# A change to a kernel

A Trainium2 kernel in raw Bass. Each change is traced through the code before it is run; then its result is given, and at the end why.

## The inputs

From the reference program:

~~~python
D_MODEL = 1024
BATCH = 1
SEQ = 512
DEPTH = 2
DEC_BATCH = 8
DEC_SEQ = 4
PAST_LEN = 2048
PAGE_SIZE = 128
N_MIXERS = 2
N_ATTN_LAYERS = (DEPTH + 1) // 2
N_CONV_LAYERS = DEPTH // 2
HEAD_DIM = 64
N_HEADS = D_MODEL // HEAD_DIM
N_KV_HEADS = 4
GQA_GROUP = N_HEADS // N_KV_HEADS
WINDOW = 128
BLOCK = WINDOW
WIN_BUF = min(WINDOW, PAST_LEN)
CONV_WIDTH = 31
D_CONV = D_MODEL
N_GROUPS = 4
EXPERTS_PER_GROUP = 8
N_EXPERTS = N_GROUPS * EXPERTS_PER_GROUP
TOP_K_IN_GROUP = 2
D_EXPERT = D_MODEL // 4
EPS = 1e-6
NEG_INF = -1e30
kernel_name = 'hybrid_swa_sink_conformer_hmoe_step'
_drawn_inputs = setup_inputs
def setup_inputs(seed: int = 0) -> dict:
    key = jax.random.key(seed)
    ks = jax.random.split(key, 32)
    f32 = jnp.float32
    def nrm(k, shape, scale):
        return jax.random.normal(k, shape, f32) * scale
    qkv_out = (N_HEADS + 2 * N_KV_HEADS) * HEAD_DIM
    return {
        'x_prompt': nrm(ks[0], (BATCH, SEQ, D_MODEL), 1.0),
        'x_sample': nrm(ks[1], (DEC_BATCH, DEC_SEQ, D_MODEL), 1.0),
        'cache_k': nrm(ks[2], (N_ATTN_LAYERS, DEC_BATCH, WIN_BUF, N_KV_HEADS, HEAD_DIM), 1.0),
        'cache_v': nrm(ks[3], (N_ATTN_LAYERS, DEC_BATCH, WIN_BUF, N_KV_HEADS, HEAD_DIM), 1.0),
        'state_conv': nrm(ks[4], (N_CONV_LAYERS, DEC_BATCH, CONV_WIDTH - 1, D_CONV), 1.0),
        'w_qkv': nrm(ks[5], (N_ATTN_LAYERS, D_MODEL, qkv_out), D_MODEL ** -0.5),
        'w_o': nrm(ks[6], (N_ATTN_LAYERS, N_HEADS * HEAD_DIM, D_MODEL), (N_HEADS * HEAD_DIM) ** -0.5),
        'attn_sinks': nrm(ks[7], (N_ATTN_LAYERS, N_HEADS), 0.5),
        'w_pw1': nrm(ks[8], (N_CONV_LAYERS, D_MODEL, 2 * D_CONV), D_MODEL ** -0.5),
        'b_pw1': nrm(ks[9], (N_CONV_LAYERS, 2 * D_CONV), 0.02),
        'w_dw': nrm(ks[10], (N_CONV_LAYERS, CONV_WIDTH, D_CONV), CONV_WIDTH ** -0.5),
        'b_dw': nrm(ks[11], (N_CONV_LAYERS, D_CONV), 0.02),
        'conv_ln_g': 1.0 + nrm(ks[12], (N_CONV_LAYERS, D_CONV), 0.02),
        'conv_ln_b': nrm(ks[13], (N_CONV_LAYERS, D_CONV), 0.02),
        'w_pw2': nrm(ks[14], (N_CONV_LAYERS, D_CONV, D_MODEL), D_CONV ** -0.5),
        'b_pw2': nrm(ks[15], (N_CONV_LAYERS, D_MODEL), 0.02),
        'norm_mix_g': 1.0 + nrm(ks[16], (DEPTH, D_MODEL), 0.02),
        'norm_ffn_g': 1.0 + nrm(ks[17], (DEPTH, D_MODEL), 0.02),
        'w_group_router': nrm(ks[18], (DEPTH, D_MODEL, N_GROUPS), D_MODEL ** -0.5),
        'b_group_router': nrm(ks[19], (DEPTH, N_GROUPS), 0.01),
        'w_expert_router': nrm(ks[20], (DEPTH, D_MODEL, N_EXPERTS), D_MODEL ** -0.5),
        'b_expert_router': nrm(ks[21], (DEPTH, N_EXPERTS), 0.01),
        'w_gate': nrm(ks[22], (DEPTH, N_EXPERTS, D_MODEL, D_EXPERT), D_MODEL ** -0.5),
        'w_up': nrm(ks[23], (DEPTH, N_EXPERTS, D_MODEL, D_EXPERT), D_MODEL ** -0.5),
        'w_down': nrm(ks[24], (DEPTH, N_EXPERTS, D_EXPERT, D_MODEL), D_EXPERT ** -0.5),
        'final_norm_g': 1.0 + nrm(ks[25], (D_MODEL,), 0.02),
    }
def setup_inputs(seed=0):
    import zlib
    import numpy as np
    out = dict(_drawn_inputs(seed))
    spreads = {}
    factors = {}
    for name, (base, spread) in spreads.items():
        noise = np.random.default_rng([zlib.crc32(name.encode()), seed]).standard_normal(out[name].shape)
        drawn = base * np.exp(spread * noise) if base else spread * noise
        out[name] = jnp.asarray(drawn.astype(out[name].dtype))
    for name, factor in factors.items():
        out[name] = (out[name] * factor).astype(out[name].dtype)
    return out
~~~

## The kernel

This version passes the check below. Parts that the changes do not touch are left out, as marked.

~~~python
from contextlib import ExitStack
import numpy as np
import concourse.bass as bass
from concourse import mybir
from concourse.alu_op_type import AluOpType as ALU
F32 = mybir.dt.float32
F32R = mybir.dt.float32r
I32 = mybir.dt.int32
U32 = mybir.dt.uint32
ACT = mybir.ActivationFunctionType
AX_X = mybir.AxisListType.X
ds = bass.ds
P = 128
D = 1024
KT = D // P
NP, NB, NQ = 512, 8, 4
NS = NB * NQ
T = NP + NS
TH = T // 2
NT = 5
# ... lines 21 to 26 left out
UW = HIST + NP + NB * SEG
NG, EG, NE = 4, 8, 32
NR = NG + NE
# ... lines 30 to 38 left out
V_MIX, V_FFN, V_BA, V_BG, V_BDW, V_LNG, V_LNB, V_BPW2, V_DW = 0, 2, 4, 5, 6, 7, 8, 9, 10
NV = V_DW + CW
PE_TAPS = 3
ACT_TAPS = 8
END_TAPS = 10
def rows_of(t):
    return P if t < 4 else NS
class Steps:
    def __init__(self, eng, sem, start=0):
        self.eng, self.sem, self.start, self.n = eng, sem, start, 0
    def wait_before_last(self):
        self.eng.wait_ge(self.sem, self.start + self.n - 1)
    def done(self, ins):
        ins.then_inc(self.sem, 1)
        self.n += 1
    def wait(self):
        self.eng.wait_ge(self.sem, self.start + self.n)
    def link(self, ins):
        self.done(ins)
        self.wait()
# ... lines 59 to 63 left out
def hybrid_step(nc, x_prompt, x_sample, cache_k, cache_v, state_conv, w_qkv, w_o, attn_sinks,
# ... lines 65 to 72 left out
    def sem(name):
        in_use.append(nc.alloc_semaphore(name))
        return in_use[-1]
# ... lines 76 to 79 left out
    with ctx:
        ps = ctx.enter_context(nc.psum_tensor("ps", [P, 8, 512], F32))
        x_T = sb("x_T", [P, KT, T])
        at = {}
        at["h_T"] = nc.sbuf_base
        h_T = sb("h_T", [P, KT, T])
# ... lines 86 to 91 left out
        areaB = sb("areaB", [P, KT * UW])
# ... lines 93 to 95 left out
        ident = sb("ident", [P, P])
        ones = sb("ones", [P, P])
        before = sb("before", [P, P])
        slot_no = sb("slot_no", [P, P])
        chan = sb("chan", [P, KT, NV])
        w_route = sb("w_route", [P, KT, NG + NE])
        small = sb("small", [P, 160])
# ... lines 103 to 128 left out
        NK = WIN + NS
        s_bias = scratch[:, 6144:6144 + NB * NK].rearrange("p (b s) -> p b s", b=NB)
        s_q_new = scratch[:, 7424:7424 + KT * NS].rearrange("p (b k t) -> p b k t", b=NB, k=KT)
        s_pick, s_sink_col, s_row = scratch[0:H, 7680:7808], small[0:H, 32:33], small[:, 34:36]
        s_sink8 = small[:, 36:37]
        half = lambda a: a.rearrange("p (c t) -> p c t", c=2)
# ... lines 135 to 138 left out
        ring_down = lambda s: ring[:, s, 4096:6144].rearrange("p (k n) -> p k n", n=D)
        columns_landed = {}
        def columns(w, at):
            return w.rearrange("(k p) n -> p k n", p=P)[:, :, ds(at, P)]
        def first_columns(sp, name, w, at):
            columns_landed[name] = [nc.alloc_semaphore(f"{name}_weights_landed{s}") for s in range(2)]
            for s in range(2):
# ... lines 146 to 152 stand in the diff
        def load_down(sp, l, e, s):
            sp.dma_start(ring_down(s), w_down[l, e].rearrange("(k p) n -> p k n", p=P)).then_inc(down_landed[l][s], 16)
        w_v = areaB[:, 4352:6400].rearrange("p (k n) -> p k n", k=KT)
        qk_landed, v_landed = [sem(f"qk_weights_landed{s}") for s in range(2)], sem("v_weights_landed")
        w_q = w_qkv[0][:, 0:1024].rearrange("(k p) (m a i c) -> m a i p k c", p=P, m=2, a=2, i=G4)
        def load_queries(sp, j):
            for a in range(2):
                sp.dma_start(wring[:, j % 2, :, a * DH:(a + 1) * DH], w_q[j // 4, a, j % 4]).then_inc(qk_landed[j % 2], 16)
        def load_stage():
            x_in = areaS[:, :].rearrange("p (t d) -> p t d", t=NT)
            vals = areaA[0:NV, 0:D]
# ... lines 164 to 166 left out
            turned = sem("x_turned")
            copied = sem("x_copied")
            with nc.Block() as block:
                @block.sync
                def _(sp):
                    for t in range(NT):
                        src = x_prompt2[t * P:(t + 1) * P, :] if t < 4 else x_sample2
                        sp.dma_start(x_in[0:rows_of(t), t, :], src).then_inc(landed[t], 16)
# ... lines 175 to 183 left out
                def _(gp):
# ... lines 185 to 190 left out
                    c.wait()
# ... lines 192 to 196 left out
                def _(pe):
# ... lines 198 to 201 left out
                    mm.then_inc(turned, 1)
                    for t in range(NT):
# ... lines 204 to 210 left out
                        mm.then_inc(turned, 1)
                @block.vector
                def _(v):
                    v.wait_ge(turned, 1)
                    v.tensor_copy(chan[:, :, :].rearrange("p k n -> p (k n)"), ps[:, 7, 0:KT * NV]).then_inc(copied, 1)
                    for t in range(NT):
                        r, b = rows_of(t), 2 * (t % 3)
                        v.wait_ge(turned, t + 2)
                        v.tensor_copy(x_T[:, :, t * P:t * P + r],
                                      ps[:, b:b + 2, :].rearrange("p b (k t) -> p (b k) t", t=P)[:, :, 0:r]).then_inc(copied, 1)
        std, rstd = areaS[:, 0:T], areaS[:, T:2 * T]
        def norm_stage(name):
            sq = areaS[:, 2 * T:4 * T].rearrange("p (b t) -> p b t", b=2)
            squared, used, rooted = sem(name + "_squared"), sem(name + "_used"), sem(name + "_rooted")
            with nc.Block() as block:
                @block.scalar
                def _(act):
                    for k in range(KT):
                        if k >= 2:
                            act.wait_ge(used, k - 1)
                        nc.scalar.activation(sq[:, k % 2, :], x_T[:, k, :], ACT.Square).then_inc(squared, 1)
                    act.wait_ge(used, KT)
                    nc.scalar.activation(half(std), ps[:, 0:2, 0:TH], ACT.Sqrt, scale=1.0 / D,
                                         bias=eps_col).then_inc(rooted, 1)
                    act.wait_ge(rooted, 1)
# ... lines 236 to 243 left out
        def scale_rows(v, gain, inverted, scaled, between=None):
            v.reciprocal(rstd, std).then_inc(inverted, 1)
            if between is not None:
                between()
            v.wait_ge(inverted, 1)
            for k in range(KT):
                v.scalar_tensor_tensor(h_T[:, k, :], x_T[:, k, :], chan[:, k, gain:gain + 1], rstd,
                                       ALU.mult, ALU.mult).then_inc(scaled, 1)
# ... lines 252 to 259 left out
        class Columns:
# ... lines 261 to 266 left out
            def high(self, act, s, n):
                act.wait_ge(self.landed[s], self.step * n + self.step)
                after(act, self.projected[s], n)
                nc.scalar.activation(self.w[:, s, 0], wring[:, s], ACT.Copy).then_inc(self.high_ready[s], 1)
# ... lines 271 to 273 left out
            def x_high(self, source, k):
                nc.scalar.activation(self.x[0][:, k, :], source[:, k, :], ACT.Copy).then_inc(self.x_high_ready, 1)
# ... lines 276 to 289 left out
        def qkv_stage():
            cols = Columns("qk", w_halves_C, qkv_operand, qk_landed, 32)
            projected = cols.projected
            kept = [sem(f"qk_kept{s}") for s in range(2)]
            v_projected, v_kept = sem("v_projected"), sem("v_kept")
            inverted, scaled = sem("mix0_inverted"), sem("mix0_scaled")
# ... lines 296 to 426 left out
        def prompt_attention_stage():
# ... lines 428 to 443 left out
            turned = ps[:, 4:6, :].rearrange("p c (h s) -> p (c h) s", s=P)
# ... lines 445 to 452 left out
            with nc.Block() as block:
# ... lines 454 to 542 left out
                def _(act):
                    def exps(n, g):
# ... lines 545 to 548 left out
                        for j in range(G4):
                            h = G4 * g + j
                            e = nc.scalar.activation(probs[:, g % 2, j, keys], probs[:, g % 2, j, keys], ACT.Exp,
                                                     bias=nbias[:, h:h + 1], scale=0.125,
# ... lines 553 to 575 left out
                def _(v):
# ... lines 577 to 580 left out
                    def tops(n, g):
# ... lines 582 to 593 left out
                        v.tensor_scalar(nbias[:, hs], top[:, hs], -0.125, None, ALU.mult).then_inc(topped, 1)
# ... lines 595 to 600 left out
                    def keep_out(n):
                        v.wait_ge(o_turned, n + 1)
                        v.tensor_copy(o_T[:, :, ds(n * P, P)], turned).then_inc(o_kept, 1)
                    def attend(n, first, last):
# ... lines 605 to 619 left out
                        v.reciprocal(inv, total).then_inc(norm_step, 1)
# ... lines 621 to 627 left out
                        v.tensor_tensor(o_blk.rearrange("p (h d) -> p h d", h=H), mix.rearrange("p (h d) -> p h d", h=H),
                                        inv.unsqueeze(2).to_broadcast([P, H, DH]),
                                        ALU.mult).then_inc(normed, 1)
# ... lines 631 to 633 left out
        def sample_attention_stage():
# ... lines 635 to 643 left out
            turned, kept, mixed = sem("sample_turned"), sem("sample_kept"), sem("sample_mixed")
# ... lines 645 to 648 left out
            with nc.Block() as block:
# ... lines 650 to 665 left out
                def _(pe):
# ... lines 667 to 678 left out
                    mm.then_inc(turned, 1)
# ... lines 680 to 683 left out
                    pe.wait_ge(kept, 2)
# ... lines 685 to 699 left out
                def _(act):
                    act.wait_ge(shifted, 2)
                    nc.scalar.activation(probs, probs, ACT.Exp, scale=0.125).then_inc(exped, 1)
                    nc.scalar.activation(gap, gap, ACT.Exp, scale=0.125).then_inc(exped, 1)
                    act.wait_ge(turned, 1)
                    nc.scalar.activation(p_T.rearrange("p b r -> p (b r)"), ps[:, 0:2, :].rearrange("p c n -> p (c n)"),
                                         ACT.Copy).then_inc(kept, 1)
                @block.vector
                def _(v):
# ... lines 709 to 713 left out
                    s.wait()
                    s.link(v.tensor_reduce(top, probs, AX_X, ALU.max))
                    s.link(v.tensor_scalar(top, top, s_sink8, None, ALU.max))
                    v.tensor_tensor(probs, probs, top.unsqueeze(2).to_broadcast([P, NB, NK]), ALU.subtract).then_inc(shifted, 1)
                    v.tensor_scalar(gap, top, -1.0, s_sink8, ALU.mult, ALU.add).then_inc(shifted, 1)
# ... lines 719 to 722 left out
                    v.tensor_tensor(probs, probs, inv.unsqueeze(2).to_broadcast([P, NB, NK]), ALU.mult).then_inc(ready, 1)
                    v.wait_ge(turned, 1)
                    v.tensor_copy(pn_T.rearrange("p b r -> p (b r)"), ps[0:NS, 2:4, :].rearrange("p c n -> p (c n)")).then_inc(kept, 1)
                    v.wait_ge(k_turned, 1)
                    v.tensor_copy(k_out, ps[:, 5, 0:256]).then_inc(k_kept, 1)
                    v.tensor_copy(ks_out, ps[0:NS, 5, 256:512]).then_inc(k_kept, 1)
# ... lines 729 to 733 left out
                    for g in range(HKV):
                        for a in range(2):
                            first = 32 * g + 16 * (g // 2) + NQ * a
                            for i in range(2):
                                src = spread[DH * a:DH * a + DH, :, first + 8 * i:first + 8 * i + NQ]
                                dst = o_T[DH * a:DH * a + DH, 2 * g + i, NP:T].rearrange("p (b t) -> p b t", t=NQ)
                                v.tensor_copy(dst, src).then_inc(o_kept, 1)
                    v.wait_ge(o_kept, 16)
        ln_std = areaS[:, 2048 + 2 * T:2048 + 3 * T]
        def project_back_stage(name, w, w_halves, operand, norm, offset, l, rows_stored, stores):
            sq = areaB[:, 0:2 * T].rearrange("p (b t) -> p b t", b=2)
            gateup_landed[l] = [sem(f"gateup_landed{l}{s}") for s in range(RING)]
            down_landed[l] = [sem(f"down_landed{l}{s}") for s in range(RING)]
            cols = Columns(name, w_halves, back_operand, columns_landed[name], 16)
# ... lines 748 to 761 stand in the diff
                            sp.dma_start(wring[:, s], columns(w, (2 * n + s) * P)).then_inc(cols.landed[s], 16)
                    for s in range(RING):
                        load_gateup(sp, l, s, s)
                        load_down(sp, l, s, s)
                    sp.wait_ge(rows_stored, 16 * stores)
                @block.gpsimd
# ... lines 768 to 771 left out
                def _(pe):
                    def sums(k, s, first, last):
                        pe.wait_ge(squared, k + 1)
                        for c in range(2):
                            mm = pe.matmul(ps[:, 4 + c, 0:TH], ones[:, :], sq[:, s, c * TH:(c + 1) * TH],
# ... lines 777 to 791 left out
                def _(v):
                    if norm:
                        v.reciprocal(ln_std, ln_std).then_inc(inverted, 1)
                    if norm:
                        v.wait_ge(inverted, 1)
                    for k in range(KT):
                        if norm:
                            v.tensor_tensor(operand[:, k, :], operand[:, k, :], ln_std, ALU.mult).then_inc(scaled, 1)
                        if k < 2:
                            cols.low(v, k, 0)
                    def add(n, last):
                        for s in range(2):
                            v.wait_ge(cols.projected[s], n + 1)
                            xs = half(x_T[:, ds(2 * n + s, 1), :].rearrange("p k t -> p (k t)"))
                            off = 0.0 if offset is None else \
                                chan[:, ds(2 * n + s, 1), offset:offset + 1].rearrange("p k n -> p (k n)")
                            v.scalar_tensor_tensor(xs, ps[:, 2 * s:2 * s + 2, 0:TH], off, xs,
                                                   ALU.add, ALU.add).then_inc(added[s], 1)
                            if not last:
# ... lines 811 to 816 stand in the diff
                    for s in range(2):
                        cols.high(act, s, 0)
                    for k in range(KT):
                        if norm:
                            act.wait_ge(scaled, k + 1)
                            nc.scalar.activation(operand[:, k, :], operand[:, k, :], ACT.Silu,
                                                 scale=chan[:, k, V_LNG:V_LNG + 1], bias=chan[:, k, V_LNB:V_LNB + 1]).then_inc(out, 1)
                            act.wait_ge(out, k + 1)
                        cols.x_high(operand, k)
                    def square(n, first, last):
                        for s in range(2):
# ... lines 828 to 832 left out
                            nc.scalar.activation(sq[:, s, :], x_T[:, ds(2 * n + s, 1), :].rearrange("p k t -> p (k t)"),
# ... lines 834 to 838 left out
        def conv_stage():
# ... lines 840 to 847 left out
            inverted, scaled = sem("mix1_inverted"), sem("mix1_scaled")
# ... lines 849 to 865 left out
            with nc.Block() as block:
                @block.sync
                def _(sp):
                    sp.dma_start(conv_sample[0, :, 0:HIST - NQ], state_conv[0, :, NQ:HIST]).then_inc(stored, 16)
                    with sp.Fori(1, KT) as k:
# ... lines 871 to 873 left out
                        sp.dma_start(wring[:, 1], columns(w, k * P + D)).then_inc(landed[1], 16)
                    sp.wait_ge(stored, 16)
                @block.tensor
                def _(pe):
# ... lines 878 to 883 left out
                    def value(k, ready=None):
                        pe.wait_ge(landed[0], 16 * k + 16)
                        after(pe, u_done, 2 * k)
                        matmul_block(pe, 0, h_T, ready).then_inc(val_done, 1)
                    def gate(k):
                        pe.wait_ge(landed[1], 16 * k + 16)
                        after(pe, sig_done, k)
                        matmul_block(pe, 1, h_T).then_inc(gate_done, 1)
# ... lines 892 to 933 left out
                def _(act):
                    def diags(k, b):
                        for j in range(PE_TAPS):
                            d = nc.scalar.activation(diag[:, b, j, :], ident[:, :], ACT.Copy,
                                                     scale=chan[:, ds(k, 1), V_DW + j:V_DW + j + 1].rearrange("p k n -> p (k n)"))
                        d.then_inc(diag_ready, 1)
                    def sigmoid(k):
                        act.wait_ge(gate_done, k + 1)
                        after(act, u_done, 2 * k)
                        nc.scalar.activation(half(sig), ps[:, 2:4, 0:TH], ACT.Sigmoid,
                                             bias=chan[:, ds(k, 1), V_BG:V_BG + 1].rearrange("p k n -> p (k n)")).then_inc(sig_done, 1)
                    def multiply(k, first):
                        act.wait_ge(u_done, 2 * k + 2)
                        for m in range(ACT_TAPS):
# ... lines 948 to 951 left out
                            nc.scalar.activation(products[:, m % 4, :], shifted(k, PE_TAPS + m), ACT.Copy,
                                                 scale=col(k, V_DW + PE_TAPS + m)).then_inc(product_ready, 1)
# ... lines 954 to 965 left out
                    for j in range(END_TAPS):
                        at = V_DW + CW - END_TAPS + j
                        nc.scalar.activation(end_diag[:, j, :], ident[:, :], ACT.Copy, scale=chan[:, 7, at:at + 1]).then_inc(end_diag_ready, 1)
                    multiply(7, False)
                @block.vector
                def _(v):
# ... lines 972 to 993 left out
                    def taps(k, b, js, steps, own):
                        for j in js:
                            if j == VEC_FIRST:
                                o = v.tensor_scalar(acc2(b), shifted(k, j), col(k, V_DW + j), None, ALU.mult)
                            else:
                                a = (acc2, acc2 if own else acc)[(j - VEC_FIRST) % 2](b)
                                if own:
                                    steps.wait()
# ... lines 1002 to 1005 left out
                    def conv(k, b, last):
# ... lines 1007 to 1012 left out
                        steps.wait()
# ... lines 1014 to 1058 left out
        def layernorm_stage():
# ... lines 1060 to 1068 left out
            rooted = sem("ln_rooted")
            with nc.Block() as block:
# ... lines 1071 to 1085 left out
                def _(v):
                    v.tensor_copy(fresh_T.rearrange("p k (b t) -> p k b t", b=NB), u_seg[:, :, :, HIST:SEG]).then_inc(fresh_ready, 1)
                    for k in range(KT):
                        v.scalar_tensor_tensor(half(c_T[:, k, :]), ps[:, 0:2, 0:TH], -1.0 / D, half(c_T[:, k, :]),
                                               ALU.mult, ALU.add).then_inc(centred, 1)
                    v.wait_ge(u_turned, 1)
                    v.tensor_copy(tail, ps[0:HIST, 4:6, :].rearrange("p c n -> p (c n)")).then_inc(u_kept, 1)
                    v.tensor_copy(fresh, ps[0:NS, 6:8, :].rearrange("p c n -> p (c n)")).then_inc(u_kept, 1)
# ... lines 1094 to 1101 left out
                def _(act):
# ... lines 1103 to 1108 left out
                    nc.scalar.activation(half(ln_std), ps[:, 2:4, 0:TH], ACT.Sqrt, scale=1.0 / D, bias=eps_col).then_inc(rooted, 1)
                    act.wait_ge(rooted, 1)
# ... lines 1111 to 1115 left out
        logits = part(NT * (NG + NE)).rearrange("p (t e) -> p t e", t=NT)
# ... lines 1117 to 1131 left out
        hid_buf = areaB[:, 3072:3072 + 3 * F].rearrange("p (a f) -> p a f", a=3)
        gated, hid, hid_T = hid_buf[0:CAP, 0], hid_buf[0:CAP, 1], hid_buf[:, 2, 0:2 * CAP].rearrange("p (k r) -> p k r", k=2)
        def make_table(v, steps, match_ready, table_made, n):
# ... lines 1135 to 1138 left out
            number = ps[0:CAP, 3, 256:256 + NE]
            steps.link(v.tensor_scalar(far, number, 0.0, FAR, ALU.is_equal, ALU.mult))
            steps.link(v.scalar_tensor_tensor(pair_of, number, -1.0, far, ALU.add, ALU.add))
            steps.link(v.tensor_scalar(far, pair_of, float(T), -float(T), ALU.is_ge, ALU.mult))
            steps.link(v.tensor_tensor(tok_of, pair_of, far, ALU.add))
        TABLE_STEPS = 4
        def table_matmuls(pe, table_made):
            for c in range(2 * NT):
                mm = pe.matmul(ps[0:CAP, 3, 256:256 + NE], match[:, c, :], tagged[c // NT][:, c % NT, :],
# ... lines 1148 to 1171 stand in the diff
                @block.gpsimd
                def _(gp):
                    gp.iota(pair_no, [[T, 2], [P, NT]], base=1, channel_multiplier=1,
                            allow_small_or_imprecise_dtypes=True).then_inc(filled, 1)
                    gp.iota(g_rev, [[-1, NE]], base=NE, channel_multiplier=0,
                            allow_small_or_imprecise_dtypes=True).then_inc(filled, 1)
# ... lines 1178 to 1199 stand in the diff
                    for t in range(NT):
                        r = rows_of(t)
                        mm = pe.transpose(route_rows[0:r, t, :], logits_T[:, t * P:t * P + r], ident[0:NR, 0:NR])
                    mm.then_inc(logits_done, 1)
                    for t in range(1, NT):
                        turn(t)
                    pe.wait_ge(choice_ready, 1)
                    for t in range(NT):
                        out = rank_cols[:, t * NE:(t + 1) * NE]
                        for u in range(t + 1):
                            pe.matmul(out, (before if u == t else ones)[:, :], taken[:, u, :], start=(u == 0), stop=(u == t))
                    for u in range(NT):
                        mm = pe.matmul(count_cols, ones[:, :], taken[:, u, :], start=(u == 0), stop=(u == NT - 1))
# ... lines 1213 to 1215 left out
                @block.scalar
                def _(act):
                    nc.scalar.activation(half(std), ps[:, 4:6, 0:TH], ACT.Sqrt, scale=1.0 / D, bias=eps_col).then_inc(rooted, 1)
                    def keep(t):
                        r, b = rows_of(t), h_banks[t % 3]
                        act.wait_ge(turned, t + 1)
# ... lines 1222 to 1231 stand in the diff
                    nc.scalar.activation(g_exp, g_exp, ACT.Exp).then_inc(exped, 1)
                    nc.scalar.activation(tie, tie, ACT.Exp).then_inc(exped, 1)
                    keep(4)
                @block.vector
                def _(v):
# ... lines 1237 to 1251 stand in the diff
                    s.link(v.tensor_tensor(g_hot, g_hot, rev(NG), ALU.mult))
                    s.link(v.tensor_reduce(tie, g_hot, AX_X, ALU.max))
                    s.link(v.tensor_tensor(g_hot, g_hot, wide(tie, NG), ALU.is_equal))
                    s.link(v.tensor_tensor(g_exp, group, wide(g_top, NG), ALU.subtract))
                    by_group = lambda a: a.rearrange("p t (g e) -> p (t g) e", g=NG)
                    g_flat = g_hot.rearrange("p t g -> p (t g)").unsqueeze(2).to_broadcast([P, NT * NG, EG])
                    s.link(v.tensor_scalar(by_group(hot), g_flat, -1.0, -LOW, ALU.add, ALU.mult))
                    s.link(v.tensor_copy(taken, expert))
                    s.link(v.tensor_tensor(by_group(taken), by_group(taken), g_flat, ALU.mult))
                    s.link(v.tensor_tensor(taken, taken, hot, ALU.add))
                    for c, top in enumerate((e_top, e_next)):
                        s.link(v.tensor_reduce(top, taken, AX_X, ALU.max))
                        s.link(v.tensor_tensor(hot, taken, wide(top, NE), ALU.is_equal))
                        s.link(v.tensor_tensor(hot, hot, rev(NE), ALU.mult))
                        s.link(v.tensor_reduce(tie, hot, AX_X, ALU.max))
                        s.link(v.tensor_tensor(picked[c], hot, wide(tie, NE), ALU.is_equal))
# ... lines 1268 to 1272 left out
                    s.wait()
# ... lines 1274 to 1297 left out
        def expert_stage(l):
# ... lines 1299 to 1301 left out
            turned, turned_kept = sem(f"rows_turned{l}"), sem(f"rows_T_kept{l}")
# ... lines 1303 to 1359 left out
            with nc.Block() as block:
                @block.sync
                def _(sp):
# ... lines 1363 to 1376 left out
                    sp.wait_ge(down_split, NE - RING)
# ... lines 1378 to 1437 left out
                def _(act):
                    def turned_rows(x):
                        act.wait_ge(turned, x.e + 1)
                        keep_turned(act, x.s).then_inc(turned_kept, 1)
                    def hidden(x):
                        act.wait_ge(hid_turned, x.e + 1)
                        nc.scalar.activation(hid_halves[:, 0], turned_hid_T, ACT.Copy).then_inc(hid_high, 1)
                    def down_high_half(x):
                        act.wait_ge(down_landed[l][x.s], 16 * x.q + 16)
                        after(act, down_done, x.e)
                        nc.scalar.activation(down_halves[:, 0], ring_down(x.s), ACT.Copy).then_inc(down_high, 1)
                    def out(x):
                        act.wait_ge(down_done, x.e + 1)
                        after(act, scattered[x.s], 16 * x.q)
                        nc.scalar.activation(rows_out[0:CAP, x.s, 0:512], ps[0:CAP, 4, :], ACT.Copy).then_inc(out_kept, 1)
# ... lines 1453 to 1468 left out
                def _(v):
                    def out(x):
                        v.wait_ge(down_done, x.e + 1)
                        after(v, scattered[x.s], 16 * x.q)
                        v.tensor_copy(rows_out[0:CAP, x.s, 512:D], ps[0:CAP, 5, :]).then_inc(out_kept, 1)
# ... lines 1474 to 1479 left out
                    def step(x, first, final):
# ... lines 1481 to 1485 left out
                        v.tensor_tensor(hid, gated, ps[0:CAP, 2, F:2 * F], ALU.mult).then_inc(hid_ready, 1)
# ... lines 1487 to 1493 left out
        def overflow_stage(l, turn_rows, gate_and_up, turn_hidden, down, keep_turned, silu_gate, keep_hidden_T,
# ... lines 1495 to 1498 left out
            with nc.Block() as block:
# ... lines 1500 to 1531 left out
                def _(pe):
# ... lines 1533 to 1535 left out
                    def body(e, n, j):
                        pe.wait_ge(o["gathered"], 16 * n + 16)
                        turn_rows(pe, 0).then_inc(o["turned"], 1)
# ... lines 1539 to 1548 left out
                def _(act):
                    def body(e, n, j):
                        act.wait_ge(o["turned"], n + 1)
# ... lines 1552 to 1557 left out
                        nc.scalar.activation(rows_out[0:CAP, 0, 0:512], ps[0:CAP, 4, :], ACT.Copy).then_inc(o["out_kept"], 1)
                    over(act, body)
                @block.vector
                def _(v):
                    def table(j):
                        v.wait_ge(o["idle"], NE * j + 1)
# ... lines 1564 to 1567 left out
                    def body(e, n, j):
                        v.wait_ge(o["silued"], n + 1)
                        v.tensor_tensor(hid, gated, ps[0:CAP, 2, F:2 * F], ALU.mult).then_inc(o["hid_ready"], 1)
                        v.wait_ge(o["down_done"], n + 1)
                        v.tensor_copy(rows_out[0:CAP, 0, 512:D], ps[0:CAP, 5, :]).then_inc(o["out_kept"], 1)
                    over(v, body, table)
        def combine_stage(l):
            final = l == 1
            flat = ring[:, :, :].rearrange("p s n -> p (s n)")
            pairs = flat[:, 0:NT * 2 * D].rearrange("p (t c n) -> p t c n", t=NT, c=2)
# ... lines 1578 to 1584 stand in the diff
                by_choice = pair_rows.rearrange("(c t) n -> t c n", c=2)
                for t in range(NT):
                    r = rows_of(t)
                    sp.dma_start(pairs[0:r, t], by_choice[t * P:t * P + r]).then_inc(landed[t], 16)
            def to_stream():
                first_scaled, mixed = sem("first_scaled"), sem("pairs_mixed")
                turned, added = sem("mixed_turned"), sem("mixed_added")
                with nc.Block() as block:
                    @block.sync
                    def _(sp):
                        load_pairs(sp)
                        sp.dma_start(state_rows, state_conv[0].rearrange("(i b) r n -> (b r) i n", i=2)).then_inc(state_landed, 16)
                        first_columns(sp, "pw1", w_pw1[0], (0, D))
                    @block.scalar
                    def _(act):
                        for t in range(NT):
                            r = rows_of(t)
                            act.wait_ge(landed[t], 16)
                            nc.scalar.activation(x_rows[0:r, t, :], pairs[0:r, t, 0, :], ACT.Copy,
                                                 scale=weight[0:r, t:t + 1]).then_inc(first_scaled, 1)
                    @block.tensor
                    def _(pe):
                        for t in range(NT):
# ... lines 1608 to 1614 left out
                            mm.then_inc(turned, 1)
                    @block.vector
                    def _(v):
                        def mix(t):
                            r = rows_of(t)
                            v.wait_ge(first_scaled, t + 1)
                            v.scalar_tensor_tensor(x_rows[0:r, t, :], pairs[0:r, t, 1, :], weight[0:r, NT + t:NT + t + 1],
                                                   x_rows[0:r, t, :], ALU.mult, ALU.add).then_inc(mixed, 1)
                        def add(t):
                            r = rows_of(t)
                            v.wait_ge(turned, t + 1)
# ... lines 1626 to 1634 left out
            def to_outputs():
                turned, summed = sem("x_rows_turned"), sem("final_summed")
                first_added, squared, rooted, inverted = sem("first_added"), sem("final_squared"), sem("final_rooted"), sem("final_inverted")
                scaled, gain_landed, y_stored = sem("y_scaled"), sem("gain_landed"), sem("y_stored")
                y_ready = [sem(f"y_ready{t}") for t in range(NT)]
                on_pool = (1, 3)
                with nc.Block() as block:
# ... lines 1642 to 1652 left out
                    def _(pe):
                        for t in range(NT):
# ... lines 1655 to 1660 left out
                            mm.then_inc(turned, 1)
                    @block.gpsimd
                    def _(gp):
                        gp.dma_start(gain, final_norm_g.rearrange("(a n) -> a n", a=1).to_broadcast([P, D])).then_inc(gain_landed, 16)
                        gp.wait_ge(gain_landed, 16)
                        for n, t in enumerate(on_pool):
                            r = rows_of(t)
                            gp.wait_ge(scaled, n + 1)
                            gp.tensor_tensor(pairs[0:r, t, 1, :], pairs[0:r, t, 0, :], gain[0:r, :], ALU.mult).then_inc(y_ready[t], 1)
                    @block.scalar
                    def _(act):
                        def root(t):
                            r = rows_of(t)
                            act.wait_ge(summed, t + 1)
                            nc.scalar.activation(square[0:r, :], x_rows[0:r, t, :], ACT.Square,
                                                 accum_out=ssq[0:r, t:t + 1]).then_inc(squared, 1)
                            act.wait_ge(squared, t + 1)
                            nc.scalar.activation(rstd[0:r, t:t + 1], ssq[0:r, t:t + 1], ACT.Sqrt, scale=1.0 / D,
                                                 bias=eps_col[0:r]).then_inc(rooted, 1)
                        for t in range(NT):
                            root(t)
                            if t in on_pool:
                                act.wait_ge(inverted, t + 1)
                                r = rows_of(t)
                                nc.scalar.activation(pairs[0:r, t, 0, :], x_rows[0:r, t, :], ACT.Copy,
                                                     scale=rstd[0:r, t:t + 1]).then_inc(scaled, 1)
                    @block.vector
                    def _(v):
                        def add_up(t):
                            r = rows_of(t)
                            v.wait_ge(turned, t + 1)
                            v.wait_ge(landed[t], 16)
                            v.scalar_tensor_tensor(x_rows[0:r, t, :], pairs[0:r, t, 0, :], weight[0:r, t:t + 1],
                                                   banks(t)[0:r].rearrange("p c n -> p (c n)"), ALU.mult, ALU.add).then_inc(first_added, 1)
                            v.wait_ge(first_added, t + 1)
                            v.scalar_tensor_tensor(x_rows[0:r, t, :], pairs[0:r, t, 1, :], weight[0:r, NT + t:NT + t + 1],
                                                   x_rows[0:r, t, :], ALU.mult, ALU.add).then_inc(summed, 1)
                        def finish(t):
                            r = rows_of(t)
                            v.wait_ge(rooted, t + 1)
                            v.reciprocal(rstd[0:r, t:t + 1], rstd[0:r, t:t + 1]).then_inc(inverted, 1)
                            if t in on_pool:
                                return
                            v.wait_ge(inverted, t + 1)
                            v.wait_ge(gain_landed, 16)
                            v.scalar_tensor_tensor(pairs[0:r, t, 1, :], x_rows[0:r, t, :], rstd[0:r, t:t + 1], gain[0:r, :],
                                                   ALU.mult, ALU.mult).then_inc(y_ready[t], 1)
# ... lines 1708 to 1759 left out
~~~

## The check

Each version is built for the chip and then run in the instruction-level simulator with its race detector on. The run must end, and the outputs must be finite and agree with the reference within bounds. A version can fail by a data race, a semaphore race, a deadlock, NaN or inf, wrong values, a read of memory that it has not written, or a refusal by the build. The simulator fills memory that was never written with NaN and refuses most reads of bytes that still belong to an earlier tile.

## Change 1, to the kernel above

~~~diff
--- before.py
+++ after.py
@@ -146,7 +146,8 @@
                 sp.dma_start(wring[:, s], columns(w, at[s])).then_inc(columns_landed[name][s], 16)
         gateup_landed, down_landed = {}, {}
         route_landed = {}
-        b_col = small[0:NR, 80:81]
+        b_rows = small[:, 84:84 + NR]
+        route_scaled = {}
         def load_gateup(sp, l, e, s):
             sp.dma_start(ring_gate(s), w_gate[l, e].rearrange("(k p) f -> p k f", p=P)).then_inc(gateup_landed[l][s], 16)
             sp.dma_start(ring_up(s), w_up[l, e].rearrange("(k p) f -> p k f", p=P)).then_inc(gateup_landed[l][s], 16)
@@ -748,14 +749,14 @@
             added = [sem(f"{name}_added{s}") for s in range(2)]
             squared, summed = sem(f"{name}_squared"), sem(f"{name}_summed")
             inverted, scaled, out = sem(f"{name}_inverted"), sem(f"{name}_scaled"), sem(f"{name}_operand_ready")
-            route_landed[l] = sem(f"route_weights_landed{l}")
+            route_landed[l], route_scaled[l] = sem(f"route_weights_landed{l}"), sem(f"route_weights_scaled{l}")
             with nc.Block() as block:
                 @block.sync
                 def _(sp):
                     sp.dma_start(w_route[:, :, 0:NG], w_group_router[l].rearrange("(k p) g -> p k g", p=P)).then_inc(route_landed[l], 16)
                     sp.dma_start(w_route[:, :, NG:NR], w_expert_router[l].rearrange("(k p) g -> p k g", p=P)).then_inc(route_landed[l], 16)
-                    sp.dma_start(b_col[0:NG], b_group_router[l:l + 1, :].rearrange("l g -> g l")).then_inc(route_landed[l], 16)
-                    sp.dma_start(b_col[NG:NR], b_expert_router[l:l + 1, :].rearrange("l g -> g l")).then_inc(route_landed[l], 16)
+                    sp.dma_start(b_rows[:, 0:NG], b_group_router[l:l + 1, :].to_broadcast([P, NG])).then_inc(route_landed[l], 16)
+                    sp.dma_start(b_rows[:, NG:NR], b_expert_router[l:l + 1, :].to_broadcast([P, NE])).then_inc(route_landed[l], 16)
                     with sp.Fori(1, 4) as n:
                         for s in range(2):
                             sp.wait_ge(cols.ready[s], n)
@@ -811,6 +812,9 @@
                                 cols.low(v, s, n + 1)
                     with v.Fori(0, 3) as n:
                         add(n, False)
+                    v.wait_ge(route_landed[l], 64)
+                    v.tensor_tensor(w_route[:, :, :], w_route[:, :, :], chan[:, :, V_FFN + l:V_FFN + l + 1].to_broadcast([P, KT, NR]),
+                                    ALU.mult).then_inc(route_scaled[l], 1)
                     add(3, True)
                 @block.scalar
                 def _(act):
@@ -1148,24 +1152,29 @@
                                start=(c == 0), stop=(c == 2 * NT - 1))
             mm.then_inc(table_made, 1)
         def route_stage(l):
-            std, rstd = areaB[:, 0:T], areaB[:, T:2 * T]
+            std, gain_rows = areaB[:, 0:T], areaB[:, 1024:2048]
+            rstd = small[:, 124:124 + NT]
+            std_turned, inverted, gain_landed = sem(f"std_turned{l}"), sem(f"rstd_ready{l}"), sem(f"gain_rows_landed{l}")
+            h_scaled, h_ready = sem(f"h_rows_scaled{l}"), sem(f"h_rows_ready{l}")
             h_out = areaB[:, 2048:2048 + 3 * D].rearrange("p (b n) -> p b n", b=3)
             logits_T = areaB[0:NR, 5120:5120 + T]
-            rooted, scaled, logits_T_done, logits_T_kept = sem(f"rooted{l}"), sem(f"h_scaled{l}"), sem(f"logits_T_done{l}"), sem(f"logits_T_kept{l}")
-            logits_done, turned, kept = sem(f"logits_done{l}"), sem(f"h_turned{l}"), sem(f"h_kept{l}")
+            rooted, logits_T_done, logits_T_kept = sem(f"rooted{l}"), sem(f"logits_T_done{l}"), sem(f"logits_T_kept{l}")
+            logits_done, turned = sem(f"logits_done{l}"), sem(f"x_turned{l}")
             filled, step, exped = sem(f"route_filled{l}"), sem(f"route_step{l}"), sem(f"route_exped{l}")
             dif_ready, choice_ready, ranked = sem(f"route_dif_ready{l}"), sem(f"choice_ready{l}"), sem(f"ranked{l}")
             match_ready, table_made = sem(f"match_ready{l}"), sem(f"table_made{l}")
             h_stored = [sem(f"h_rows_stored{l}{b}") for b in range(3)]
             h_banks = (4, 6, 0)
+            std_cols = ps[:, 2, NT * NR:NT * NR + NT]
             route_rows = ps[:, 2, 0:NT * NR].rearrange("p (t e) -> p t e", t=NT)
             rank_cols, count_cols = ps[:, 3, 0:NT * NE], ps[:, 3, NT * NE:(NT + 1) * NE]
             with nc.Block() as block:
                 @block.sync
                 def _(sp):
+                    sp.dma_start(gain_rows, norm_ffn_g[l:l + 1, :].to_broadcast([P, D])).then_inc(gain_landed, 16)
                     for t in range(NT):
                         r = rows_of(t)
-                        sp.wait_ge(kept, t + 1)
+                        sp.wait_ge(h_ready, t + 1)
                         sp.dma_start(h_rows[t * P:t * P + r, :], h_out[0:r, t % 3, :]).then_inc(h_stored[t % 3], 16)
                     for b in range(3):
                         sp.wait_ge(h_stored[b], 16 * (2 if b < 2 else 1))
@@ -1178,22 +1187,31 @@
                     gp.memset(logits, 0.0).then_inc(filled, 1)
                     gp.memset(rows_in, 0.0).then_inc(filled, 1)
                     gp.wait_ge(filled, 4)
+                    gp.wait_ge(gain_landed, 16)
+                    for t in range(NT):
+                        r = rows_of(t)
+                        gp.wait_ge(h_scaled, t + 1)
+                        gp.tensor_tensor(h_out[0:r, t % 3, :], h_out[0:r, t % 3, :], gain_rows[0:r, :], ALU.mult).then_inc(h_ready, 1)
                 @block.tensor
                 def _(pe):
-                    pe.wait_ge(route_landed[l], 64)
+                    pe.wait_ge(route_scaled[l], 1)
                     for k in range(KT):
-                        pe.wait_ge(scaled, k + 1)
                         for c in range(2):
-                            mm = pe.matmul(ps[0:NR, c, 0:TH], w_route[:, k, :], h_T[:, k, c * TH:(c + 1) * TH],
+                            mm = pe.matmul(ps[0:NR, c, 0:TH], w_route[:, k, :], x_T[:, k, c * TH:(c + 1) * TH],
                                            start=(k == 0), stop=(k == KT - 1))
                     mm.then_inc(logits_T_done, 1)
+                    pe.wait_ge(rooted, 1)
+                    for t in range(NT):
+                        r = rows_of(t)
+                        mm = pe.matmul(std_cols[0:r, t:t + 1], std[0:1, t * P:t * P + r], ones[0:1, 0:1], start=True, stop=True)
+                    mm.then_inc(std_turned, 1)
                     def turn(t):
                         r, b = rows_of(t), h_banks[t % 3]
                         if t >= 3:
-                            pe.wait_ge(kept, t - 2)
+                            pe.wait_ge(h_scaled, t - 2)
                         for k in range(KT):
                             mm = pe.transpose(ps[0:r, b + k // 4, (k % 4) * P:(k % 4 + 1) * P],
-                                              h_T[:, k, t * P:t * P + r], ident[:, :])
+                                              x_T[:, k, t * P:t * P + r], ident[:, :])
                         mm.then_inc(turned, 1)
                     turn(0)
                     pe.wait_ge(logits_T_kept, 1)
@@ -1222,10 +1240,10 @@
                         if t >= 3:
                             act.wait_ge(h_stored[t % 3], 16)
                         nc.scalar.activation(h_out[0:r, t % 3, :], ps[0:r, b:b + 2, :].rearrange("p c n -> p (c n)"),
-                                             ACT.Copy).then_inc(kept, 1)
-                    act.wait_ge(route_landed[l], 64)
+                                             ACT.Copy, scale=rstd[0:r, t:t + 1]).then_inc(h_scaled, 1)
                     act.wait_ge(logits_T_done, 1)
-                    nc.scalar.activation(half(logits_T), ps[0:NR, 0:2, 0:TH], ACT.Identity, bias=b_col).then_inc(logits_T_kept, 1)
+                    nc.scalar.activation(half(logits_T), ps[0:NR, 0:2, 0:TH], ACT.Copy).then_inc(logits_T_kept, 1)
+                    act.wait_ge(inverted, 2)
                     for t in range(4):
                         keep(t)
                     act.wait_ge(dif_ready, 1)
@@ -1237,15 +1255,17 @@
                     s = Steps(v, step)
                     wide = lambda a, n: a.unsqueeze(2).to_broadcast([P, NT, n])
                     rev = lambda n: g_rev[:, NE - n:NE].unsqueeze(1).to_broadcast([P, NT, n])
-                    v.wait_ge(rooted, 1)
-                    s.link(v.reciprocal(rstd, std))
-                    for k in range(KT):
-                        v.scalar_tensor_tensor(h_T[:, k, :], x_T[:, k, :], chan[:, k, V_FFN + l:V_FFN + l + 1], rstd,
-                                               ALU.mult, ALU.mult).then_inc(scaled, 1)
+                    v.wait_ge(std_turned, 1)
+                    v.reciprocal(rstd[:, 0:4], std_cols[:, 0:4]).then_inc(inverted, 1)
+                    v.reciprocal(rstd[0:NS, 4:5], std_cols[0:NS, 4:5]).then_inc(inverted, 1)
+                    v.wait_ge(inverted, 2)
                     v.wait_ge(logits_done, 1)
                     v.wait_ge(filled, 3)
-                    s.done(v.tensor_copy(logits[:, 0:4, :], route_rows[:, 0:4, :]))
-                    s.link(v.tensor_copy(logits[0:NS, 4, :], route_rows[0:NS, 4, :]))
+                    for t in range(NT):
+                        r = rows_of(t)
+                        s.done(v.scalar_tensor_tensor(logits[0:r, t, :], route_rows[0:r, t, :], rstd[0:r, t:t + 1], b_rows[0:r, :],
+                                                      ALU.mult, ALU.add))
+                    s.wait()
                     group, expert = logits[:, :, 0:NG], logits[:, :, NG:NG + NE]
                     s.link(v.tensor_reduce(g_top, group, AX_X, ALU.max))
                     s.link(v.tensor_tensor(g_hot, group, wide(g_top, NG), ALU.is_equal))
@@ -1578,7 +1598,7 @@
             x_rows = flat[:, NT * 2 * D:NT * 3 * D].rearrange("p (t n) -> p t n", t=NT)
             gain = areaC[:, 0:D]
             square = areaC[:, D:2 * D]
-            ssq, rstd = small[:, 120:125], small[:, 125:130]
+            ssq, rstd = small[:, 140:145], small[:, 145:150]
             landed = [sem(f"pairs_landed{l}{t}") for t in range(NT)]
             banks = lambda t: ps[:, 2 * (t % 4):2 * (t % 4) + 2, :]
             def load_pairs(sp):
~~~

### Trace

1. The hunks in order.
   - `b_col` (`small` column 80) becomes `b_rows = small[:, 84:84 + NR]`, columns 84 to 119. `route_scaled` is new.
   - `project_back_stage` loads both router biases broadcast to 128 partitions, on the same `route_landed[l]`.
   - Vector scales `w_route` by the FFN gain before `add(3, True)`.
   - `route_stage` puts `gain_rows` at `areaB[1024:2048]`, `rstd` at `small` 124 to 128, and `std_cols` at bank 2, columns 180 to 184.
   - Sync loads `gain_rows` and now stores on `h_ready`. Pool multiplies `h_out` by the gain.
   - PE multiplies `x_T`, turns `std` into columns and transposes `x_T`.
   - Scalar copies the logits without bias and scales rows by `rstd`.
   - Vector inverts `std_cols` and scales and biases the logits.
   - In `combine_stage`, `ssq, rstd` move to `small` 140 to 149.

2. Are the biases and router weights complete when used? Four DMAs give 4 × 16 = 64. `v.wait_ge(route_landed[l], 64)` takes the full total, and the Trainium skill's DMA page says only the full count means all data has landed. The multiply then increments `route_scaled` and PE waits for 1. Scalar's removed wait on 64 guarded only the `b_col` bias, which is gone. `b_rows` is read by Vector, which took the 64 itself.

3. Is the algebra equal? The old logit was the sum over d of w·(x·g·rstd), plus b. The new one sums (w·g)·x, then multiplies by `rstd[0:r, t:t+1]` and adds `b_rows[0:r, :]` per token row. The stored row was x·g·rstd; now Scalar applies `rstd` and Pool applies `gain_rows`. These agree up to fp32 rounding.

4. The turn of `std`: lhsT is `std[0:1, t*P:t*P+r]` and rhs is `ones[0:1, 0:1]`, so K = 1, M = r and N = 1. For t = 0, 128 tokens go to column 180. For t = 4, tokens 512 to 543 go to partitions 0 to 31 of column 184. `pe.wait_ge(rooted, 1)` precedes it. Every product is a single group with `start=True`, so clearing bits in bank 2 loses no partial sum. Vector inverts columns 0 to 3 on all rows and column 4 on `0:NS`, so no unwritten PSUM is read.

5. `rstd` readers: both reciprocals increment `inverted`, and Scalar waits `inverted, 2` before `keep(0)`. Vector waits 2 before using it as a scalar. The same-engine read is therefore covered.

6. The `h_out` ring has slots 0, 1, 2, 0, 1. For t = 0, Scalar writes slot 0 (`h_scaled` 1), Pool waits for 1 and writes in place (`h_ready` 1), and Sync waits for 1 and stores (`h_stored[0]` 16). For t = 3, Scalar waits `h_stored[0] >= 16`, which follows Pool's read of slot 0. PE's `turn(3)` waits `h_scaled >= 1` before rewriting banks 4 and 5. For t = 4, `h_stored[1] >= 16` and `h_scaled >= 2` play the same parts. Pool's needs are `filled` 4 and `gain_landed` 16, neither dependent on Scalar, so no cycle forms. Sync ends with 32, 32 and 16, matching its loop.

7. Banks 4 and 5: the Sqrt reads `ps[:, 4:6]` while `turn(0)` writes 4 and 5. Removing the `scaled` waits could have exposed this, but PE now passes `pe.wait_ge(rooted, 1)` first. Banks 0 and 1 are read by the logits copy. `turn(2)` writes them after PE's `pe.wait_ge(logits_T_kept, 1)`, which closes that pair.

8. Bank 2 now has two users. Which line keeps Vector's reads of `std_cols` apart from PE's transposes into `route_rows`? Vector runs `v.wait_ge(std_turned, 1)` and then `v.reciprocal(rstd[:, 0:4], std_cols[:, 0:4])`, a read of bank 2 in all quadrants. PE, after `mm.then_inc(std_turned, 1)`, runs `turn(0)` into banks 4 and 5 with no wait. It then waits `logits_T_kept, 1` and issues `pe.transpose(route_rows[0:r, t, :], ...)` into bank 2.

9. Could `logits_T_kept` imply the reciprocals finished? Scalar issues `act.wait_ge(logits_T_done, 1)`, the copy that increments `logits_T_kept`, and only afterwards `act.wait_ge(inverted, 2)`. Its earlier instruction is the Sqrt. No Vector increment of this block lies on that path. PE never waits on `inverted` before these transposes. The first PE wait depending on it is `h_scaled` in `turn(3)`, after `logits_done`.

10. Do disjoint columns excuse it? The bytes are 0 to 179 against 180 to 184, both in the same 2 KiB bank. The Trainium skill's PSUM page says two engines on one bank and quadrant collide even at different addresses, and that the guard must go by bank × quadrant. So a TensorE write and a VectorE read of bank 2 are unordered. The eight transposes of `turn(0)` give Vector some time, which makes overlap less likely but orders nothing.

11. Operand rules: the reciprocal has one PSUM input. The logits op takes PSUM `route_rows`, an SBUF pointer scalar and SBUF `b_rows`, all starting at partition 0. Pool touches only SBUF. The step count is five `done` calls and then `s.wait()` for 5, so no link is missed.

12. Overlap of `gain_rows`: the previous `sq` ends at 2T = 1088, so columns 1024 to 1087 are shared. `sq` was read by PE's sums in the earlier block. The route block's Sqrt reads those sums at its start without a wait, resting on that block's end. The owners of `part(...)` and `rows_in`, and other users of `small`, are in left-out lines, so those overlaps stay open.

13. Weighing: data flow, counts and shapes hold where printed. The fault met first is the unordered pair in bank 2, Vector's reciprocals of `std_cols` against PE's transposes into `route_rows`, in the first `route_stage`. It holds on the dependency graph whatever the timing, though a detector that needs actual overlap or shared bytes might let it through. The forecast is a data race by PSUM bank conflict.

Verdict before the run: it fails with a data race (chance of passing: 36 in 100).

### Result

The version failed with a data race.

~~~text
PsumBankConflict: PSUM bank conflict (core 0): DVE READ(ps) and the earlier PE WRITE(ps) both use PSUM bank 2, partitions 0-31, and nothing orders them: the earlier instruction is PE instruction #1512 and engine DVE is only synchronized with PE instructions through #1499.
Prior Instruction I-2457 :  PE Matmult out=[dt.float32@ps_set+1168:[[4096, 32], [1, 36]]] in=[dt.float32@ident_set:[[128, 36], [1, 36]], dt.float32@areaB_set+5632:[[6512, 36], [1, 32]]] start_tensor_calc=True stop_tensor_calc=True is_transpose=True tile_size=(64, 32) tile_position=(0, 0)  update:S[logits_done0]++1
Current Instruction I-2548 : DVE Reciprocal wait:S[std_turned0]>=1 out=[dt.float32@small_set+124:[[160, 128], [1, 4]]] in=[dt.float32@ps_set+1204:[[4096, 128], [1, 4]]]  update:S[rstd_ready0]++1
Prior Instruction Traceback:
  File 
~~~

## Trying a fix

Steps 8 to 10 found this. `DVE Reciprocal` is the read of `std_cols[:, 0:4]`; `PE Matmult`, updating `logits_done0`, is the last `route_rows` transpose, #1512. `std_turned0` orders DVE only through #1499. PE must wait for both reciprocals. The traceback is cut.

~~~diff
--- before.py
+++ after.py
@@ -1216,4 +1216,5 @@
                     turn(0)
                     pe.wait_ge(logits_T_kept, 1)
+                    pe.wait_ge(inverted, 2)
                     for t in range(NT):
                         r = rows_of(t)
~~~

Both reciprocals increment `inverted`, so its count of 2 puts their reads of bank 2 before every `route_rows` transpose. Vector needs only `std_turned` for them, which PE has already signalled, so no cycle arises; `logits_done` orders the later logits reads. No bytes or semaphores are added. What remains is a fault hidden behind this one: an overlap of `gain_rows` or `small` with left-out owners, or a routing choice altered by rounding. A pass is likelier. Chance of passing: 77 in 100.

The patched version passed the check.

The run confirms that the wait closes the bank 2 pair and that no other fault then shows in the check; the patched version was not run on a chip. The patch cures the fault and keeps the whole change. It gives up the freedom of the five `route_rows` transposes to start before the reciprocals end. "PE must wait for both reciprocals" is too strong: a bank with its later writes already ordered after these reads would also do.

## Why change 1 failed

The rule goes by bank × quadrant: the Trainium skill's PSUM page says that such an overlap raises `PSUM_COLLISION` and mostly gives the reader wrong data. A chip would be harmed whenever the two overlap in time (not run).

In this stage, the kernel before the change read `route_rows` in bank 2 from Vector after `v.wait_ge(logits_done, 1)`, so Vector had no read of that bank ahead of the transposes.

The trace in hindsight. The forecast was right. Steps 8 to 10 decided it: step 9 showed that `logits_T_kept` carries no Vector progress of this block, and step 10 applied the bank × quadrant rule despite disjoint columns, though it calls columns 0 to 179 and 180 to 184 bytes. Step 6's closing list of Pool's needs leaves out `h_scaled`, which Scalar raises; no cycle forms all the same, because `keep(0)` to `keep(2)` wait for no store. The result settles step 13's doubt whether a detector needs "actual overlap or shared bytes": PE wrote columns 144 to 179 and Vector read 180 to 183, and it still objected, on the ground that nothing orders them. Step 12 left overlaps open on left-out lines; the patched version keeps those placements and the check raised nothing there. Its `std_cols` also stays in bank 2, so the placement was sound once the order was supplied.

To carry over. When a change puts a small new result in spare columns of a PSUM bank, check that every other engine's access to that bank and quadrant, read or write, is ordered with the result's writer and its reader, by a semaphore path or the end of a block, since disjoint columns do not help. Follow the later access's wait back and confirm that it comes after the earlier access.
